# A change to a kernel

A Trainium2 kernel in Tile. Each change is traced through the code before it is run; then its result is given, and at the end why.

## The inputs

From the reference program:

~~~python
D_MODEL = 1024
BATCH = 1
SEQ = 1024
DEPTH = 2
BLOCK = 128
A_HEADS = 8
A_HEAD_DIM = 64
A_WIDTH = A_HEADS * A_HEAD_DIM
DILATED = ((128, 1), (512, 4), (2048, 16))
B_WIDTH = D_MODEL - A_WIDTH
SCONV_WIDTH = 3
IN_SPLITS = (A_WIDTH, A_WIDTH, A_WIDTH, B_WIDTH, B_WIDTH, B_WIDTH)
IN_WIDTH = sum(IN_SPLITS)
RET_HEADS = 4
RET_KDIM = D_MODEL // RET_HEADS
RET_VDIM = 2 * D_MODEL // RET_HEADS
RET_CHUNK = 128
ROPE_BASE = 10000.0
D_FF = 2816
FFN_CONV_WIDTH = 3
EPS = 1e-6
N_EVEN = (DEPTH + 1) // 2
N_ODD = DEPTH // 2
kernel_name = "hybrid_dilated_shortconv_retention_trunk"
_drawn_inputs = setup_inputs
def setup_inputs(seed: int = 0) -> dict:
    key = jax.random.key(seed)
    ks = jax.random.split(key, 24)
    nrm = lambda k, shape, s: jax.random.normal(k, shape, jnp.float32) * s
    gain = lambda k, shape: 1.0 + 0.02 * jax.random.normal(k, shape, jnp.float32)
    D = D_MODEL
    return {
        "x": jax.random.normal(ks[0], (BATCH, SEQ, D), jnp.float32),
        "even_norm": gain(ks[1], (N_EVEN, D)),
        "even_w_in": nrm(ks[2], (N_EVEN, D, IN_WIDTH), D ** -0.5),
        "even_q_gain": gain(ks[3], (N_EVEN, A_HEAD_DIM)),
        "even_k_gain": gain(ks[4], (N_EVEN, A_HEAD_DIM)),
        "even_sconv_w": nrm(ks[5], (N_EVEN, SCONV_WIDTH, B_WIDTH), SCONV_WIDTH ** -0.5),
        "even_w_out": nrm(ks[6], (N_EVEN, A_WIDTH + B_WIDTH, D), (A_WIDTH + B_WIDTH) ** -0.5),
        "odd_norm": gain(ks[7], (N_ODD, D)),
        "ret_wq": nrm(ks[8], (N_ODD, D, RET_HEADS * RET_KDIM), D ** -0.5),
        "ret_wk": nrm(ks[9], (N_ODD, D, RET_HEADS * RET_KDIM), D ** -0.5),
        "ret_wv": nrm(ks[10], (N_ODD, D, RET_HEADS * RET_VDIM), D ** -0.5),
        "ret_wg": nrm(ks[11], (N_ODD, D, RET_HEADS * RET_VDIM), D ** -0.5),
        "ret_gn_gain": gain(ks[12], (N_ODD, RET_HEADS, RET_VDIM)),
        "ret_wo": nrm(ks[13], (N_ODD, RET_HEADS * RET_VDIM, D), (RET_HEADS * RET_VDIM) ** -0.5),
        "ffn_norm": gain(ks[14], (DEPTH, D)),
        "ffn_w_up": nrm(ks[15], (DEPTH, D, 2 * D_FF), D ** -0.5),
        "ffn_conv_w": nrm(ks[16], (DEPTH, FFN_CONV_WIDTH, 2 * D_FF), FFN_CONV_WIDTH ** -0.5),
        "ffn_w_down": nrm(ks[17], (DEPTH, D_FF, D), D_FF ** -0.5),
    }
def setup_inputs(seed=0):
    import zlib
    import numpy as np
    out = dict(_drawn_inputs(seed))
    spreads = {}
    factors = {'even_q_gain': 8.0,
     'even_k_gain': 8.0,
     'odd_norm': 3.258,
     'ret_gn_gain': 6.847,
     'ffn_norm': 2.822}
    for name, (base, spread) in spreads.items():
        noise = np.random.default_rng([zlib.crc32(name.encode()), seed]).standard_normal(out[name].shape)
        drawn = base * np.exp(spread * noise) if base else spread * noise
        out[name] = __import__('jax').numpy.asarray(drawn.astype(out[name].dtype))
    for name, factor in factors.items():
        out[name] = (out[name] * factor).astype(out[name].dtype)
    return out
~~~

## The kernel

This version passes the check below. Parts that the changes do not touch are left out, as marked.

~~~python
from itertools import chain
import numpy as np
import concourse.bass as bass
import concourse.tile as tile
from concourse import mybir
F32 = mybir.dt.float32
F32R = mybir.dt.float32r
AF = mybir.ActivationFunctionType
ALU = mybir.AluOpType
P = 128
T = 1024
D = 1024
NT = T // P
KT = D // P
HALF = 512
DFF = 2816
NFF = DFF // P
AH = 8
EPS = 1e-6
RAW = 5
HL = 7
KH = NFF // 2
AHEAD = 2
LOADS = 4
FILL = (1, 2)
PLAN = "s0 q0 s1 q1 r0 t0 s2 q2 c0 r1 t1 s3 q3 c1 r2 t2 c2 r3 h4 t3 c3 h4"
PLAN_LATE = "t0 c0 s2 q2 t1 s3 q3 c1 r2 t2 c2 r3 t3 h4 c3 h4"
PLAN_DOWN = (
    "a0 d2 a1 d2 a2 d2 a3 d5 A0 A1 b0 b1 B0 B1",
    "d3 t0 c0 d3 t1 c1 d3 h1 d2 b2 A2 B2 b3 h1 t2 c2 h2 A3 B3 t3 c3 h4",
)
SFILL = ((1, 1, 2), (1, 0, 2))
OFILL = ((0, 1, 1, 0), (1, 1, 1, 0))
PAIRS = (((0, 2), (1, 3), (4, 6), (5, 7)), ((0, 4), (1, 5), (2, 6), (3, 7)))
ORDER = tuple(t for p in PAIRS[0] for t in p)
PASSES = ((0, 0), (0, 1), (1, 0))
def _constants():
    ident = np.eye(P, dtype=np.float32)
    delta = np.arange(P)[:, None] - (np.arange(T)[None, :] - (T - P))
# ... lines 40 to 42 left out
    mask = np.where(count > 0, np.log(np.maximum(count, 1)), -1e30).astype(np.float32)
    tri = np.ones((P, HALF), np.float32)
    tri[:, :P] = np.triu(np.ones((P, P), np.float32))
    half = 128
    inv = np.float32(10000.0) ** (-np.arange(half, dtype=np.float32) / np.float32(half))
# ... lines 48 to 51 left out
    for h in range(4):
        lg = np.log1p(-(2.0 ** (-5.0 - h)))
        dq, dk = np.exp(lg * (t - HALF)), np.exp(lg * (HALF - t)) / 16.0
        for i, tab in enumerate((cos * dq, sin * dq, cos * dk, sin * dk)):
            for s in range(2):
                rot[h, s, :, i, :] = tab[:, s * HALF : (s + 1) * HALF]
    return {"c_ident": ident, "c_mask": mask, "c_tri": tri, "c_rot": rot}
def trunk(tc, a):
    nc = tc.nc
    act, dve, pool, pe, sync = nc.scalar, nc.vector, nc.gpsimd, nc.tensor, nc.sync
    PSUM = bass.MemoryType.PSUM
    uid = [0]
    def nm(s):
        uid[0] += 1
        return f"{s}_{uid[0]}"
    class Pool:
        def __init__(self, name, side="left", space=None):
            kw = {} if space is None else {"space": space}
            if space is None:
                kw["reuse_waits"] = "tile"
            self.cm = tc.tile_pool(name=nm(name), bufs=1, side=side, **kw)
            self.p = self.cm.__enter__()
        def tile(self, shape, tag, bufs=1, dt=F32):
            return self.p.tile(shape, dt, tag=tag, name=nm(tag), bufs=bufs)
        def close(self):
            self.cm.__exit__(None, None, None)
    def psum_pool(name):
        return Pool(name, space=PSUM)
    def f(ap):
        return ap.bitcast(F32)
    def split(hi, lo, src, eng=None):
        act.copy(hi, src)
        (eng or pool).tensor_tensor(lo, src, f(hi), ALU.subtract)
    cp = Pool("cp")
    wp = Pool("wp")
    xp = Pool("xp")
    sm = Pool("sm")
    ident = cp.tile([P, P], "ident")
    mhalf = cp.tile([P, 8], "mhalf")
    cols = cp.tile([P, 30], "cols")
    qgain = cp.tile([P, 1], "qgain")
    xb = xp.tile([P, NT, D], "xb")
    def load(src, n=512):
        raw = wp.tile([P, 512], "raw", RAW)
        sync.dma_start(out=raw if n == 512 else raw.rearrange("p (a n) -> p a n", n=n), in_=src)
        return raw
    def hilo(src, into=None, eng=None):
        hl = wp.tile([P, 2, 512], "hl", HL, F32R) if into is None else into
        split(hl[:, 0, :], hl[:, 1, :], src, eng)
        return hl
    def col_block(w, c0, half):
        return load(w[half * 512 : (half + 1) * 512, c0 : c0 + P].rearrange("(a p) n -> p a n", p=P), P)
    def row_block(w, r, c0):
        return load(w[r * P : (r + 1) * P, c0 : c0 + 512])
    def w_cols(w, c0):
        b = [hilo(col_block(w, c0, i)) for i in range(2)]
        return lambda s, k: b[k // 4][:, s, (k % 4) * P : (k % 4 + 1) * P]
    def w_rows(w, r):
        return [hilo(row_block(w, r, hf * 512)) for hf in range(2)]
    def rsqrt_mean(out, ss, n, width):
        pool.tensor_scalar(out, ss, 1.0 / n, EPS, ALU.mult, ALU.add)
        pool.tensor_tensor(out, out, mhalf[:, :width], ALU.pow)
    def row_gains(g, parts):
        for i, t in enumerate(parts):
            sync.dma_start(out=t, in_=g[0:1, i * HALF : (i + 1) * HALF].to_broadcast([P, HALF]))
        return parts
    def inverse_rms(xt, junk):
        ss = sm.tile([P, 1], "ss", 4)
        act.activation(junk, xt, AF.Square, accum_out=ss)
        r = sm.tile([P, 1], "rr", 8)
        rsqrt_mean(r, ss, D, 1)
        return r
    def normed(xt, r, g, xn):
        for i in range(2):
            cs = slice(i * HALF, (i + 1) * HALF)
            dve.scalar_tensor_tensor(xn[:, cs], xt[:, cs], r, g[i], ALU.mult, ALU.mult)
        return xn
    def turn(xn, h, bank):
        pt = bank()
        for k in range(4):
            pe.transpose(pt[:, k * P : (k + 1) * P], xn[:, (4 * h + k) * P : (4 * h + k + 1) * P], ident)
        return pt.rearrange("p (k t) -> p k t", k=4)
    def combine(n, pts, xc, t12, t34):
        ts = slice(n * P, (n + 1) * P)
        b11, b12, b21, b22 = pts
        t1, t2, t3, t4 = (
            t[:, i * HALF : (i + 1) * HALF].rearrange("p (k t) -> p k t", k=4) for t in (t12, t34) for i in range(2)
        )
        def put(b, src, eng):
            split(xc[b][:, 0, :, ts], xc[b][:, 1, :, ts], src, eng)
        act.copy(t4, b12)
# ... lines 143 to 151 left out
    def strassen(w, c1, c2, xc, fp, banks, out, spare=None, lay=0):
        np_ = len(banks)
        width = HALF // np_
        subs = {11: pool, 12: pool, 22: pool} if np_ == 1 else {}
        def product(u, hl, b, first=True):
            for k in range(4):
                for i, (ws, xs) in enumerate(PASSES):
                    pe.matmul(
                        u, hl[:, ws, k * P : (k + 1) * P], xc[b][:, xs, k, cols_],
                        start=(first and k == 0 and i == 0), stop=(k == 3 and i == 2), skip_group_check=True,
                    )
        def half(u, i):
            if lay:
                return u.rearrange("p (b a t) -> p b a t", a=2, b=2)[:, i, ps_ : ps_ + 2 // np_, :]
            return u.rearrange("p (a b t) -> p a b t", a=2, b=2)[:, ps_ : ps_ + 2 // np_, i, :]
        def v(u):
            return u.rearrange("p (a t) -> p a t", t=256)
        def s_tile():
            return fp.tile([P, 512], "s", 3)
        hl = {}
        def weights(name, src, into=None):
            if name not in hl:
                hl[name] = hilo(src, into, subs.get(name, dve))
        for n, bank in enumerate(banks):
            cols_, ps_ = slice(n * width, (n + 1) * width), n
            if n == 0:
# ... lines 178 to 188 left out
                u1, u2 = fp.tile([P, T], "u", 4), fp.tile([P, T], "u", 4)
# ... lines 190 to 226 left out
    def sweep(lhs, ws, tiles, bank, after=None):
        n = len(ws)
        for t in tiles:
            for hf in range(2):
                o = bank()
                for j in range(n):
                    for i, (ls, w) in enumerate(PASSES):
                        pe.matmul(
                            o, lhs[j](ls, t), ws[j][hf][:, w, :],
                            start=(j == 0 and i == 0), stop=(j == n - 1 and i == 2),
                        )
                xs = xb[:, t, hf * 512 : (hf + 1) * 512]
                dve.tensor_tensor(xs, xs, o, ALU.add)
            if after:
                after(t)
            yield
    def run(gen):
        for _ in gen:
            pass
    xtp = Pool("xtp")
    xT = xtp.tile([P, 2, KT, T], "xT", dt=F32R)
    vp = Pool("vp")
    vf = vp.tile([P, NT, HALF], "vf")
    np_ = Pool("nrm", "right")
    w_in = a["even_w_in"][0]
    def load_x(t):
        sync.dma_start(out=xb[:, t, :], in_=a["x"][0, t * P : (t + 1) * P, :])
    load_x(0)
    sync.dma_start(out=ident, in_=a["c_ident"])
    g0 = row_gains(a["even_norm"][0:1], [np_.tile([P, HALF], f"g{i}") for i in range(2)])
    load_x(1)
    r0 = np_.tile([P, P], "r0")
# ... lines 259 to 270 left out
    def sconv(k, j):
        return cols[:, 4 * k + j : 4 * k + j + 1]
    def gncol(h, j):
        return cols[:, 12 + 4 * h + j : 13 + 4 * h + j]
    ps = psum_pool("ps1")
    def n_bank():
        return ps.tile([P, 512], "n", 4)
    def n_rows(t):
        xn = np_.tile([P, D], "xn", 2)
        return normed(xb[:, t, :], inverse_rms(xb[:, t, :], xn), g0, xn)
# ... lines 281 to 293 left out
    dve.tensor_scalar(qgain, cols[:, 28:29], cols[:, 29:30], 0.125, ALU.mult, ALU.mult)
    def natural(w, c0, half, banks):
        for k in range(KT):
            hl = early.pop(0) if early else hilo(row_block(w, k, c0))
            for t in range(4):
                t0 = (half * 4 + t) * P
                for i, (xs, ws) in enumerate(PASSES):
                    pe.matmul(
                        banks[t], xT[:, xs, k, t0 : t0 + P], hl[:, ws, :],
                        start=(k == 0 and i == 0), stop=(k == KT - 1 and i == 2),
                    )
    flip = [0]
    def four_banks():
        flip[0] ^= 1
        return [ps.tile([P, 512], "nu"[flip[0]], 4) for _ in range(4)]
    xq = xb.rearrange("p (c two) d -> p c two d", two=2)
    for isk in (1, 0):
        for half in range(2):
            banks = four_banks()
            natural(w_in, 512 * isk, half, banks)
            for t in range(4):
                tt = half * 4 + t
                sq = np_.tile([P, 512], "sq", 2)
                act.activation(sq, banks[t], AF.Square)
                ss = np_.tile([P, AH], "ss8", 4)
                dve.tensor_reduce(ss, sq.rearrange("p (h d) -> p h d", h=AH), mybir.AxisListType.X, ALU.add)
                r = np_.tile([P, AH], "rr8", 4)
# ... lines 321 to 327 left out
    for half in range(2):
# ... lines 329 to 336 left out
    msk = tp.tile([P, T], "msk")
    sync.dma_start(out=msk, in_=a["c_mask"])
    def halves(w, c0):
        hl = w_cols(w, c0)
        for hf in range(2):
            u = ps.tile([P, 512], "u", 2)
            for k in range(KT):
                for i, (ws, xs) in enumerate(PASSES):
                    pe.matmul(
                        u, hl(ws, k), xT[:, xs, k, hf * 512 : (hf + 1) * 512],
                        start=(k == 0 and i == 0), stop=(k == KT - 1 and i == 2),
                    )
                yield None
            yield slice(hf * 512, (hf + 1) * 512), u
    def gated_conv(c):
        z = tp.tile([P, T], "z")
# ... lines 353 to 368 left out
    def softmax(qk, qb, fill):
        probs = [], []
        for i in (2 * qb, 2 * qb + 1):
            nk = (i + 1) * P
            pr_ = [tp.tile([P, T], "p", 6) for _ in range(2)]
            mx = [None, None]
            for k0 in range(0, nk, 512):
                n = min(512, nk - k0)
                sp = [ps.tile([P, 512], "s", 3) for _ in range(2)]
# ... lines 378 to 384 left out
                for h in range(2):
                    m2 = tp.tile([P, 1], "mx", 8)
                    dve.tensor_tensor_reduce(
                        pr_[h][:, k0 : k0 + n], sp[h][:, :n], msk[:, T - nk + k0 : T - nk + k0 + n], 1.0,
                        -3e38 if mx[h] is None else mx[h], ALU.add, ALU.max, m2,
                    )
                    mx[h] = m2
                fill(1)
            for h in range(2):
                ng = tp.tile([P, 1], "ng", 4)
                dve.tensor_scalar(ng, mx[h], -1.0, None, ALU.mult)
                dn = tp.tile([P, 1], "dn", 4)
                act.activation(pr_[h][:, :nk], pr_[h][:, :nk], AF.Exp, bias=ng, accum_out=dn)
                rd = tp.tile([P, 1], "rd", 4)
                dve.reciprocal(rd, dn)
                dve.tensor_scalar(pr_[h][:, :nk], pr_[h][:, :nk], rd, None, ALU.mult)
                probs[h].append(pr_[h])
        return probs
    def weigh(probs, vh, st, head, qb, fill):
        h0 = head * 64
        pv = ps.tile([P, 256], "pv")
        def product(ph, blocks):
            for kb, col, n in blocks:
                for s in range(2):
                    pe.matmul(
                        pv[:, 256 - n :], vh[:, kb, head].rearrange("p s d -> p (s d)"),
                        ph[:, s, col : col + n], start=(kb == 0 and s == 0), stop=(kb == 2 * qb + 1 and s == 1),
                    )
        held = None
        for kg in range(qb + 1):
            pt = ps.tile([P, 512], "pt", 2)
            last = kg == qb
            blocks = []
            for kb, col, qs in ((2 * kg, 0, (0, 1)), (2 * kg + 1, 256, (1,) if last else (0, 1))):
                for n, q in enumerate(qs):
                    pe.transpose(pt[:, col + n * P : col + (n + 1) * P], probs[q][:, kb * P : (kb + 1) * P], ident)
                blocks.append((kb, col, len(qs) * P))
            w = 384 if last else 512
            ph = tp.tile([P, 2, 512], "ph", 2, dt=F32R)
            act.copy(ph[:, 0, :w], pt[:, :w])
            dve.tensor_tensor(ph[:, 1, :w], pt[:, :w], f(ph[:, 0, :w]), ALU.subtract)
            if held is not None:
                product(*held)
            held = ph, blocks
# ... lines 429 to 431 left out
        tmp = tp.tile([64, 256], "pvt", 2)
        act.copy(tmp, pv[64:128, :])
        dve.tensor_tensor(st[h0 : h0 + 64, qb * 256 : (qb + 1) * 256], pv[0:64, :], tmp, ALU.add)
    def heads(pr, fill):
        qk = tp.tile([P, 2, 2, T], "qk", dt=F32R)
        for half in range(2):
            for s in (1, 0):
                pt = ps.tile([P, 512], "pt", 2)
                for t in range(4):
                    tt = half * 4 + t
                    pe.transpose(pt[:, t * P : (t + 1) * P], xb[:, 2 * pr + s, tt * P : (tt + 1) * P], ident)
                hs = slice(half * 512, (half + 1) * 512)
                if s == 0:
                    act.mul(qk[:, s, 0, hs], pt, qgain)
                    dve.scalar_tensor_tensor(qk[:, s, 1, hs], pt, qgain, f(qk[:, s, 0, hs]), ALU.mult, ALU.subtract)
                else:
                    act.copy(qk[:, s, 0, hs], pt)
                    dve.tensor_tensor(qk[:, s, 1, hs], pt, f(qk[:, s, 0, hs]), ALU.subtract)
                fill(1)
        return qk
    def values(pr):
        vh = tp.tile([P, NT, 2, 2, 64], "vh", dt=F32R)
        vs = vf[:, :, pr * P : (pr + 1) * P].rearrange("p t (h d) -> p t h d", h=2)
        act.copy(vh[:, :, :, 0, :], vs)
        dve.tensor_tensor(vh[:, :, :, 1, :], vs, f(vh[:, :, :, 0, :]), ALU.subtract)
        return vh
    w_out = a["even_w_out"][0]
    mix = {}
    def gather(js, into, src=None):
        for j in js:
            hl = into.tile([P, 2, T], "h" if j == 6 else f"ab{j}", dt=F32R)
            split(hl[:, 0, :], hl[:, 1, :], xb[:, j, :] if src is None else src, dve if j in (1, 5, 0, 6) else None)
            mix[j] = hl
            if src is None:
                load_x(j)
    def project(js, tiles, bank, after=None):
        return sweep(
            [lambda s, t, h=mix[j]: h[:, s, t * P : (t + 1) * P] for j in js],
            [w_rows(w_out, (j // 2) + (4 if j % 2 else 0)) for j in js], tiles, bank, after,
        )
    def u_bank():
        return ps.tile([P, 512], "u", 2)
    def filler():
        for c in range(4):
            while at["heads"] <= c:
                yield
            yield from gated_conv(c)
        while at["values"] < 4 or at["pairs"] < 3:
            yield
        vp.close()
        xtp.close()
        mix["mp"] = Pool("mp")
        mix["ab"] = Pool("ab")
        gather((1, 3, 5, 7, 0, 2, 4), mix["ab"])
        for js in ((1, 3), (5, 7)):
            for _ in project(js, (1, 3, 5, 7, 0, 2, 4, 6), u_bank):
                yield from (None,) * 4
    steps = filler()
    def fill(n):
        for _ in range(n):
            next(steps, None)
    units = [(pr, qb) for pr in range(4) for qb in range(4)]
    st3 = tp.tile([P, T], "st3")
    at = {"heads": 1, "values": 1, "pairs": 0}
    qk, vh = heads(0, lambda n: None), values(0)
    held = softmax(qk, 0, lambda n: None)
    for n, (pr, qb) in enumerate(units):
        probs = held
        out = st3 if pr == 3 else xb[:, 2 * pr, :]
        fill(FILL[0])
        weigh(probs[0], vh, out, 0, qb, fill)
        if n + 1 < len(units):
            pr2, qb2 = units[n + 1]
            if pr2 != pr:
# ... lines 506 to 511 left out
        weigh(probs[1], vh, out, 1, qb, fill)
        if n + 1 < len(units) and pr2 != pr:
            vh = values(pr2)
            at["values"] += 1
            at["pairs"] += 1
    run(steps)
    mp = mix["mp"]
    gather((6,), mp, st3)
    tp.close()
    ps.close()
    ps = psum_pool("ps3")
    def o_bank():
        return ps.tile([P, 512], "o", 4)
    def b_bank():
        return ps.tile([P, 512], "b", 4)
    for js in ((0, 2), (4,)):
        run(project(js, ORDER, o_bank))
    mix["ab"].close()
    wk = Pool("wk")
    xcp = {}
    def open_xc():
        for b in (2, 5, 3, 4, 6, 1, 0):
            xcp[b] = Pool("xc", "right")
    def close_xc(*parts):
        for b in parts:
            xcp[b].close()
    def xc_tiles():
        return [xcp[b].tile([P, 2, 4, HALF], "xc", dt=F32R) for b in range(7)]
    open_xc()
    def u_tile():
        return mp.tile([P, T], "u", 4)
    def h_tile():
        return mp.tile([P, 2, T], "h", dt=F32R)
    class Norming:
        def __init__(self, g, lay=0):
            self.g = row_gains(g, [wk.tile([P, HALF], "g", 2) for _ in range(2)])
            self.pairs = PAIRS[lay]
            self.r, self.rows, self.pts = {}, {}, {}
        def play(self, plan, xc=None, sweep=None, head=None):
            for what, n in plan.split():
                n = int(n)
                if what in "sdh":
                    for _ in range(2 if what == "s" else n):
                        next(head if what == "h" else sweep)
                elif what in "qab":
                    for i in {"q": (0, 1), "a": (0,), "b": (1,)}[what]:
                        t = self.pairs[n][i]
                        self.r[t] = inverse_rms(xb[:, t, :], wk.tile([P, T], "s", 3, mybir.dt.bfloat16))
                elif what in "rAB":
                    for i in {"r": (0, 1), "A": (0,), "B": (1,)}[what]:
                        t = self.pairs[n][i]
                        self.rows[t] = normed(xb[:, t, :], self.r[t], self.g, u_tile())
                elif what == "t":
                    self.pts[n] = [turn(self.rows[t], h, b_bank) for h in range(2) for t in self.pairs[n]]
                else:
                    combine(n, self.pts[n], xc, u_tile(), u_tile())
    def first_block(w, c1, c2, xc, lay=0):
        us = []
        def spare():
            return h_tile().rearrange("p s (a n) -> p (s a) n", a=2)[:, :2, :]
        return strassen(w, c1, c2, xc, Both, (o_bank, b_bank), us, spare, lay), us
    class Both:
        @staticmethod
        def tile(shape, tag, bufs):
            return (mp if tag == "u" else wk).tile(shape, tag, bufs)
    xc = xc_tiles()
    nrm = Norming(a["ffn_norm"][0:1])
    head = first_block(a["ffn_w_up"][0], 0, NFF * P, xc)
    nrm.play(PLAN, xc, project((6,), ORDER, o_bank), head[0])
    dp = Pool("dp", space=bass.MemoryType.DRAM)
    hs = dp.tile([NFF, P, T], "hs")
    ts = dp.tile([KH, P, HALF], "ts")
    def down_steps(w):
        left, right, kept = {}, {}, {}
        pools = [Pool("qa")]
        count = [0]
        def rows(j, k):
            if len(pools) == 1 and k == 3:
                close_xc(6, 4, 3, 5, 2)
                pools.append(Pool("qb"))
            t = pools[-1].tile([P, T], "h", 6 if k < 3 else 2 * KH - 6)
            sync.dma_start(out=t, in_=hs[j * KH + k])
            return t
        def raw():
            return wp.tile([P, HALF], "raw", RAW)
        def rhs(i, j, k):
            return row_block(w, i * KH + k, j * HALF)
        def hl_tile():
            count[0] += 1
            if count[0] % 5 < 3:
                return wp.tile([P, 2, 512], "hl", HL, F32R)
            return mp.tile([P, 2, 512], "u", 4, F32R)
        def both(src, eng=dve):
            return hilo(src, hl_tile(), eng)
        def s_tile():
            return wk.tile([P, HALF], "s", 3)
        def add(o, x, y, op):
            dve.tensor_tensor(o, x, y, op)
            return o
        def load_12(k):
            left[k], right[k] = rows(0, k), rows(1, k)
            return rhs(0, 0, k), rhs(1, 0, k)
        def make_12(k, b11, b21):
            a11, a21, a12, a22 = (t[k][:, i * HALF : (i + 1) * HALF] for t in (left, right) for i in range(2))
            p1 = both(a11), both(b11)
            s1 = kept[k] = pools[k >= 3].tile([P, HALF], "s1", 3 if k < 3 else KH - 3)
            add(s1, a21, a22, ALU.add)
            p2 = both(a12), both(b21)
            add(a21, a11, a21, ALU.subtract)
            return [p1, p2]
        def load_56(k):
            return rhs(0, 0, k), rhs(0, 1, k), rhs(1, 1, k)
        def make_56(k, b11, b12, b22):
            a11, s1 = left[k][:, :HALF], kept[k]
            t1 = add(s_tile(), b12, b11, ALU.subtract)
            p5 = both(s1), both(t1)
            add(s1, s1, a11, ALU.subtract)
            t2 = add(a11, b22, t1, ALU.subtract)
            return [p5, (both(s1), both(t2))]
        def load_37(k):
            return rhs(1, 1, k), rhs(0, 1, k)
        def make_37(k, b22, b12):
            a12, s3 = right[k][:, :HALF], left[k][:, HALF:]
            s4 = add(a12, a12, kept[k], ALU.subtract)
            p3 = both(s4), both(b22)
            t3 = add(s_tile(), b22, b12, ALU.subtract)
            return [p3, (both(s3), both(t3))]
        def quarter(src):
            hl = hl_tile()
            split(hl[:, 0, :256], hl[:, 1, :256], src, dve)
            return hl
        def load_4(k):
            return (rhs(1, 0, k),)
        def make_4(k, b21):
            t4 = left[k][:, :HALF]
            add(t4, b21, t4, ALU.subtract)
            p4 = quarter(right[k][:, HALF : HALF + 256]), both(t4)
            act.dma_start(out=ts[k], in_=t4)
            return [p4]
        def load_4b(k):
            t4, a22 = raw(), raw()
            sync.dma_start(out=t4, in_=ts[k])
            sync.dma_start(out=a22[:, :256], in_=hs[KH + k, :, HALF + 256 : T])
            return t4, a22
        def make_4b(k, t4, a22):
            return [(quarter(a22[:, :256]), both(t4))]
        x, y = [o_bank() for _ in range(4)], [b_bank() for _ in range(4)]
        def product(l, r, banks, cols, start, stop):
            for o, c in zip(banks, cols):
                for i, (ls, ws) in enumerate(PASSES):
                    pe.matmul(
                        o, l[:, ls, c * P : (c + 1) * P], r[:, ws, :],
                        start=(start and i == 0), stop=(stop and i == 2), skip_group_check=True,
                    )
        def evict(banks, t0, j):
            for n, o in enumerate(banks):
                c = xb[:, t0 + n, j * HALF : (j + 1) * HALF]
                dve.tensor_tensor(c, c, o, ALU.add)
        four, two = range(4), range(2)
        groups = (
            (load_12, make_12, [(x, four, True), (y, four, True)], [(y, 0, 0), (x, 0, 0)]),
            (load_56, make_56, [(y, four, True), (x, four, False)], [(y, 4, 1), (x, 0, 1)]),
            (load_37, make_37, [(y, four, False), (x, four, False)], [(y, 0, 1), (x, 4, 1)]),
            (load_4, make_4, [(x[:2], two, False)], [(x[:2], 4, 0)]),
            (load_4b, make_4b, [(x[2:], two, False)], [(x[2:], 6, 0)]),
        )
        steps = [(g, k) for g in range(len(groups)) for k in range(KH)]
        loaded, made = {}, {}
        for n in range(-LOADS, len(steps)):
            m = n + LOADS
            if m < len(steps):
                g, k = steps[m]
                loaded[m] = groups[g][0](k)
            m = n + AHEAD
            if 0 <= m < len(steps):
                g, k = steps[m]
                made[m] = groups[g][1](k, *loaded.pop(m))
            if n >= 0:
                g, k = steps[n]
                for (l, r), (banks, cols, start) in zip(made.pop(n), groups[g][2]):
                    product(l, r, banks, cols, start and k == 0, k == KH - 1)
                if k == KH - 1:
                    for e in groups[g][3]:
                        evict(*e)
                if (g, k) == (3, KH - 1):
                    for p in pools[::-1]:
                        p.close()
            yield
    def ffn(l, xc, head, lay, tail):
        w_up, w_down = a["ffn_w_up"][l], a["ffn_w_down"][l]
        cc = wk.tile([P, 132], "cc")
        cw = a["ffn_conv_w"][l].rearrange("k (j c) -> k j c", c=P)
        def conv_columns():
            rows = u_tile()
            sync.dma_start(out=rows[:88, :P], in_=cw[0:2].rearrange("k j c -> (k j) c"))
            sync.dma_start(out=rows[:44, P : 2 * P], in_=cw[2])
            pc = o_bank()
            pe.transpose(pc[:, :88], rows[:88, :P], ident[:88, :88])
            pe.transpose(pc[:, 88:132], rows[:44, P : 2 * P], ident[:44, :44])
            dve.tensor_copy(cc, pc[:, :132])
        def wcol(k, j):
            return cc[:, 44 * k + j : 44 * k + j + 1]
        def conv(j, us):
            cs = u_tile(), u_tile()
            for jj, u, c in ((NFF + j, us[1], cs[1]), (j, us[0], cs[0])):
                act.mul(c, u, wcol(2, jj))
                for d in (1, 2):
                    dve.scalar_tensor_tensor(c[:, d:], u[:, :-d], wcol(2 - d, jj), c[:, d:], ALU.mult, ALU.add)
            act.activation(cs[0], cs[0], AF.Silu)
            dve.tensor_tensor(cs[0], cs[0], cs[1], ALU.mult)
            return cs[0]
        held = []
        def store():
            for j, h in held:
                act.dma_start(out=hs[j], in_=h)
            held.clear()
        done = [0]
        def advance(n):
            for _ in range(n):
                next(d[0])
            done[0] += n
        def until(g):
            advance(LOADS + g * KH - done[0])
        d = []
        for j in range(NFF):
            us = head[1] if j == 0 else []
            steps = head[0] if j == 0 else strassen(
                w_up, j * P, (NFF + j) * P, xc, Both, ((o_bank, b_bank)[j % 2],), us, lay=lay
            )
            for n, _ in enumerate(steps):
                if n == 2:
                    store()
                if j == NFF - 1 and n >= 3:
                    if n == 3:
                        close_xc(0, 1)
                        d.append(down_steps(w_down))
                    advance(1)
            if j == 0:
                conv_columns()
            held.append((j, conv(j, us)))
        advance(2)
        store()
        tail(until, d[0])
    nxt = {}
    def to_ret(until, down):
        until(3)
        nrm = Norming(a["odd_norm"][0:1], 1)
        nrm.play(PLAN_DOWN[0], sweep=down)
        open_xc()
        nxt["xc"] = xc_tiles()
        nxt["head"] = first_block(a["ret_wq"][0], 0, P, nxt["xc"], 1)
        nrm.play(PLAN_DOWN[1], nxt["xc"], down, nxt["head"][0])
    ffn(0, xc, head, 0, to_ret)
    scr = dp.tile([48, P, T], "scr")
    xc = nxt["xc"]
    pairs = []
    for h in range(4):
        for name, n in (("ret_wq", 2), ("ret_wk", 2), ("ret_wv", 4), ("ret_wg", 4)):
            pairs += [(a[name][0], (h * n + i) * P, name == "ret_wg") for i in range(0, n, 2)]
    def fetch(t, h, i, n, half):
        ts = slice(half * HALF, (half + 1) * HALF)
        sync.dma_start(out=t, in_=scr[h * 12 + i : h * 12 + i + n, :, ts].rearrange("a p t -> p a t"))
        return t
    def table(t, h, half, s):
        sync.dma_start(out=t, in_=a["c_rot"][h, half, :, 2 * s : 2 * s + 2, :])
        return t
    def pair_tile():
        return u_tile().rearrange("p (a t) -> p a t", a=2)
    def fetch_q(h, half):
        q = f(h_tile()).rearrange("p s (a t) -> p s a t", a=2)
        return table(q[:, 0], h, half, 0), fetch(q[:, 1], h, 0, 2, half)
    def fetch_k(h, half):
        return table(rt[0].tile([P, 2, HALF], "tab"), h, half, 1), fetch(pair_tile(), h, 2, 2, half)
    rt = {}
    wo = a["ret_wo"][0]
    def rotate(s, tab, raw):
        u0, u1, cs, sn = raw[:, 0, :], raw[:, 1, :], tab[:, 0, :], tab[:, 1, :]
        dst = rt[1].tile([P, 2, 2, HALF], f"qk{s}", dt=F32R)
        r = rt[0].tile([P, 2, HALF], "kf") if s else pair_tile()
        for i in range(2):
            t = wk.tile([P, HALF], "s", 3)
            dve.tensor_tensor(t, u1, (sn, cs)[i], ALU.mult)
            dve.tensor_tensor(r[:, i, :], u0, (cs, sn)[i], ALU.mult)
            (dve if i == s else pool).tensor_tensor(r[:, i, :], r[:, i, :], t, (ALU.subtract, ALU.add)[i])
        split(dst[:, 0], dst[:, 1], r, dve if s else pool)
        return dst, r
    def values_h(vt, bank=b_bank):
        v = rt[2].tile([P, 2, 4, HALF], "v", dt=F32R)
        for t in range(4):
            pt = bank()
            for c in range(4):
                pe.transpose(pt[:, c * P : (c + 1) * P], vt[:, c, t * P : (t + 1) * P], ident)
            act.copy(v[:, 0, t, :], pt)
            dve.tensor_tensor(v[:, 1, t, :], pt, f(v[:, 0, t, :]), ALU.subtract)
        return v
    SOFF = (0, 512, 896, 1152)
    def scores(q, k):
        sT = rt[3].tile([P, 2, 1280], "sT", dt=F32R)
        for j in range(4):
# ... lines 811 to 818 left out
            t = wk.tile([P, HALF], "s", 3)
            dve.tensor_tensor(t[:, :n], b[:, :n], unit0["tri"][:, :n], ALU.mult)
            split(sT[:, 0, SOFF[j] : SOFF[j] + n], sT[:, 1, SOFF[j] : SOFF[j] + n], t[:, :n], (pool, dve)[j % 2])
        return sT
    def key_rows(kf):
        kn = rt[3].tile([P, 4, HALF], "ky", dt=F32R).rearrange("p t (s d) -> p t s d", s=2)
        for t in range(4):
            pt = b_bank()
            for d in range(2):
                pe.transpose(pt[:, d * P : (d + 1) * P], kf[:, d, t * P : (t + 1) * P], ident)
            act.copy(kn[:, t, 0, :], pt[:, :256])
            dve.tensor_tensor(kn[:, t, 1, :], pt[:, :256], f(kn[:, t, 0, :]), ALU.subtract)
        return kn
    def first_state(kn, v):
        pd = [o_bank(), o_bank()]
        for t in range(4):
            for d in range(2):
# ... lines 836 to 840 left out
        st = rt[3].tile([P, 2, 2, HALF], "st", dt=F32R)
        for d in range(2):
            act.copy(st[:, 0, d, :], pd[d])
            dve.tensor_tensor(st[:, 1, d, :], pd[d], f(st[:, 0, d, :]), ALU.subtract)
        return st
    def outputs(half, q, v, sT, st):
        y = f(rt[3].tile([P, 4, HALF], "ky", dt=F32R))
        for t in range(4):
# ... lines 849 to 852 left out
            for n, (l, r) in enumerate(terms):
                for i, (ls, rs) in enumerate(PASSES):
                    pe.matmul(
                        o, l[:, ls, :], r[:, rs, :], start=(n == 0 and i == 0), stop=(n == len(terms) - 1 and i == 2)
                    )
            bs, mv, r = rt[3].tile([P, 6], "bs", 2), rt[3].tile([P, 2], "mv", 2), sm.tile([P, 1], "rr", 8)
            dve.bn_stats(bs, o)
            dve.bn_aggr(mv, bs)
            rsqrt_mean(r, mv[:, 1:2], 1, 1)
            dve.tensor_scalar(y[:, t, :], o, mv[:, 0:1], r, ALU.subtract, ALU.mult)
            fill(OFILL[half][t])
        return y
    def gated(h, y, gt, last):
        yT = [yp.tile([P, 2, 2, HALF], "ya", dt=F32R)]
        yT.append(
            h_tile().rearrange("p s (c t) -> p s c t", c=2) if last else yp.tile([P, 2, 2, HALF], "yb", dt=F32R)
        )
        for c in range(4):
            pt = b_bank()
            for t in range(4):
                pe.transpose(pt[:, t * P : (t + 1) * P], y[:, t, c * P : (c + 1) * P], ident)
            dve.scalar_tensor_tensor(gt[:, c, :], pt, gncol(h, c), gt[:, c, :], ALU.mult, ALU.mult)
            d = yT[c // 2][:, :, c % 2]
            split(d[:, 0], d[:, 1], gt[:, c, :], (pool, dve)[c % 2])
        return yT
    def wo_sweep(half, h, yT, g, tiles, after=None):
        def lhs(j):
            return lambda s, t: yT[g][:, s, j, (t - 4 * half) * P : (t - 4 * half + 1) * P]
        return sweep(
            [lhs(j) for j in range(2)], [w_rows(wo, h * 4 + 2 * g + j) for j in range(2)], tiles, o_bank, after
        )
    def fetch_v(h, half):
        return fetch(rt[0].tile([P, 4, HALF], "vt"), h, 4, 4, half)
    def fetch_g(h, half):
        return fetch(rt[3].tile([P, 4, HALF], "gt"), h, 8, 4, half)
    unit0 = {}
    def last_block(steps):
        raw_q = fetch_q(0, 0)
        raw_k = fetch(pair_tile(), 0, 2, 2, 0)
        yield next(steps)
        close_xc(0)
        rt[0] = Pool("rt0")
        unit0["v"] = fetch_v(0, 0)
        unit0["tri"] = rt[0].tile([P, HALF], "tri")
        sync.dma_start(out=unit0["tri"], in_=a["c_tri"])
        yield next(steps)
        close_xc(1)
        rt[1] = Pool("rt1")
        unit0["q"] = rotate(0, *raw_q)
        unit0["k"] = rotate(1, table(rt[0].tile([P, 2, HALF], "tab"), 0, 0, 1), raw_k)
        yield next(steps)
        close_xc(6)
        rt[2] = Pool("rt2")
        unit0["vs"] = values_h(unit0["v"], o_bank)
        yield from steps
        close_xc(4, 3, 5, 2)
        rt[3] = Pool("rt3")
    for n, (w, c0, gate) in enumerate(pairs):
        us = [] if n else nxt["head"][1]
        steps = strassen(w, c0, c0 + P, xc, Both, ((b_bank, o_bank)[n % 2],), us, lay=1) if n else nxt["head"][0]
        run(steps if n + 1 < len(pairs) else last_block(steps))
        for i, u in enumerate(us):
            if gate:
                act.activation(u, u, AF.Silu)
            act.dma_start(out=scr[2 * n + i], in_=u)
    yp = Pool("yp")
    units = [(h, half) for h in range(4) for half in range(2)]
    (q, _), (k, kf) = unit0["q"], unit0["k"]
    v, gt = unit0["vs"], fetch_g(0, 0)
    steps = iter(())
    for n, (h, half) in enumerate(units):
        more = n + 1 < len(units)
        sT = scores(q, k)
        fill(SFILL[half][0])
# ... lines 927 to 937 left out
            v = values_h(vt)
        if more:
            run(steps)
        else:
            fill(2)
        yT = gated(h, y, gt, not more)
        if not more:
            run(steps)
            nrm = Norming(a["ffn_norm"][1:2])
            nrm.play("q0 r0 q1 r1")
        if more:
            gt = fetch_g(*units[n + 1])
            tiles = range(4 * half, 4 * half + 4)
            steps = chain(*[wo_sweep(half, h, yT, g, tiles) for g in range(2)])
    run(wo_sweep(half, h, yT, 0, ORDER[4:]))
    for p in (yp, rt[3], rt[2], rt[1], rt[0]):
        p.close()
    open_xc()
    xc = xc_tiles()
    head = first_block(a["ffn_w_up"][1], 0, NFF * P, xc)
    nrm.play(PLAN_LATE, xc, wo_sweep(half, h, yT, 1, ORDER[4:]), head[0])
    def to_out(until, down):
        def put(t, cs=slice(0, D)):
            sync.dma_start(out=a["out"][0, t * P : (t + 1) * P, cs], in_=xb[:, t, cs])
        until(3)
        next(down)
        next(down)
        for t in range(4):
            put(t)
            next(down)
        for t in (6, 7):
            put(t, slice(HALF, D))
        for _ in range(5):
            next(down)
        next(down)
        next(down)
        for t in (4, 5):
            put(t)
        run(down)
        for t in (6, 7):
            put(t, slice(0, HALF))
    ffn(1, xc, head, 0, to_out)
    for p in (ps, dp, wk, mp, sm, xp, wp, cp):
        p.close()
_INS = [
# ... lines 983 to 986 left out
def kernel(**inputs):
# ... lines 988 to 991 left out
    for name, v in [(n, inputs[n]) for n in _INS] + list(_constants().items()):
        v = np.ascontiguousarray(v)
        arrays[f"in_{name}"] = v
        aps[name] = nc.dram_tensor(f"in_{name}", v.shape, mybir.dt.from_np(v.dtype), kind="ExternalInput").ap()
    aps["out"] = nc.dram_tensor("out_0", (1, T, D), F32, kind="ExternalOutput").ap()
# ... lines 997 to 1001 left out
~~~

## The check

Each version is built for the chip and then run in the instruction-level simulator with its race detector on. The run must end, and the outputs must be finite and agree with the reference within bounds. A version can fail by a data race, a semaphore race, a deadlock, NaN or inf, wrong values, a read of memory that it has not written, or a refusal by the build. The simulator fills memory that was never written with NaN and refuses most reads of bytes that still belong to an earlier tile. Tile gives a tile its slot at its first write; tiles of one tag take their slots in the order in which the code first writes them, while other ready work may be reordered; a deadlock over slots is found when the kernel is built. The race detector takes semaphore waits and drains, with what follows from them, as order. Queue order serves between TensorE's matmuls and transposes, except in the row-tile case below; on another engine it does not order a compute instruction's write after an earlier compute instruction's read, whatever the distance. It also counts as data races, when nothing orders them, two engines on one PSUM bank and 32-partition quadrant, reads included; two matmuls from different row tiles of one tiling mode into one bank and quadrant; and two Pool instructions in which different Q7 cores both read or both write the same 16 partitions, the cores being counted from each operand's start partition. A wait on an engine's compute instruction covers its earlier compute instructions. Most reads of SBUF or PSUM bytes last written under another tensor's name are refused, padding included.

## Change 1, to the kernel above

~~~diff
--- before.py
+++ after.py
@@ -23,11 +23,11 @@
 AHEAD = 2
 LOADS = 4
 FILL = (1, 2)
-PLAN = "s0 q0 s1 q1 r0 t0 s2 q2 c0 r1 t1 s3 q3 c1 r2 t2 c2 r3 h4 t3 c3 h4"
-PLAN_LATE = "t0 c0 s2 q2 t1 s3 q3 c1 r2 t2 c2 r3 t3 h4 c3 h4"
+PLAN = "s0 q0 s1 q1 r0 t0 s2 q2 c0 r1 s3 q3 t1 c1 h1 r2 t2 h1 c2 r3 h1 t3 h1 c3 h4"
+PLAN_LATE = "d1 t0 d1 c0 r1 d1 t1 d1 c1 d2 q2 h1 r2 d1 t2 d1 q3 h1 c2 r3 h1 t3 h1 c3 h4"
 PLAN_DOWN = (
-    "a0 d2 a1 d2 a2 d2 a3 d5 A0 A1 b0 b1 B0 B1",
-    "d3 t0 c0 d3 t1 c1 d3 h1 d2 b2 A2 B2 b3 h1 t2 c2 h2 A3 B3 t3 c3 h4",
+    "a0 d2 a1 d2 a2 d2 a3 d2 A0 d3 b0 b1 B0 A1 B1",
+    "d1 t0 d1 c0 d4 t1 c1 d3 h1 d2 b2 A2 B2 b3 h1 t2 c2 h2 A3 B3 t3 c3 h4",
 )
 SFILL = ((1, 1, 2), (1, 0, 2))
 OFILL = ((0, 1, 1, 0), (1, 1, 1, 0))
@@ -459,14 +459,18 @@
     mix = {}
     def gather(js, into, src=None):
         for j in js:
-            hl = into.tile([P, 2, T], "h" if j == 6 else f"ab{j}", dt=F32R)
-            split(hl[:, 0, :], hl[:, 1, :], xb[:, j, :] if src is None else src, dve if j in (1, 5, 0, 6) else None)
+            if j == 4:
+                hl = [mix["mp"].tile([P, T], "u", 5, F32R) for _ in range(2)]
+            else:
+                t = into.tile([P, 2, T], "h" if j == 6 else f"ab{j}", dt=F32R)
+                hl = [t[:, s, :] for s in range(2)]
+            split(*hl, xb[:, j, :] if src is None else src, dve if j in (1, 5, 0, 6) else None)
             mix[j] = hl
             if src is None:
                 load_x(j)
     def project(js, tiles, bank, after=None):
         return sweep(
-            [lambda s, t, h=mix[j]: h[:, s, t * P : (t + 1) * P] for j in js],
+            [lambda s, t, h=mix[j]: h[s][:, t * P : (t + 1) * P] for j in js],
             [w_rows(w_out, (j // 2) + (4 if j % 2 else 0)) for j in js], tiles, bank, after,
         )
     def u_bank():
@@ -524,8 +528,7 @@
         return ps.tile([P, 512], "o", 4)
     def b_bank():
         return ps.tile([P, 512], "b", 4)
-    for js in ((0, 2), (4,)):
-        run(project(js, ORDER, o_bank))
+    run(project((0, 2), ORDER, o_bank))
     mix["ab"].close()
     wk = Pool("wk")
     xcp = {}
@@ -539,7 +542,7 @@
         return [xcp[b].tile([P, 2, 4, HALF], "xc", dt=F32R) for b in range(7)]
     open_xc()
     def u_tile():
-        return mp.tile([P, T], "u", 4)
+        return mp.tile([P, T], "u", 5)
     def h_tile():
         return mp.tile([P, 2, T], "h", dt=F32R)
     class Norming:
@@ -573,11 +576,11 @@
     class Both:
         @staticmethod
         def tile(shape, tag, bufs):
-            return (mp if tag == "u" else wk).tile(shape, tag, bufs)
+            return u_tile() if tag == "u" else wk.tile(shape, tag, bufs)
     xc = xc_tiles()
     nrm = Norming(a["ffn_norm"][0:1])
     head = first_block(a["ffn_w_up"][0], 0, NFF * P, xc)
-    nrm.play(PLAN, xc, project((6,), ORDER, o_bank), head[0])
+    nrm.play(PLAN, xc, project((4, 6), ORDER, o_bank), head[0])
     dp = Pool("dp", space=bass.MemoryType.DRAM)
     hs = dp.tile([NFF, P, T], "hs")
     ts = dp.tile([KH, P, HALF], "ts")
@@ -600,7 +603,7 @@
             count[0] += 1
             if count[0] % 5 < 3:
                 return wp.tile([P, 2, 512], "hl", HL, F32R)
-            return mp.tile([P, 2, 512], "u", 4, F32R)
+            return mp.tile([P, 2, 512], "u", 5, F32R)
         def both(src, eng=dve):
             return hilo(src, hl_tile(), eng)
         def s_tile():
@@ -629,32 +632,35 @@
             t2 = add(a11, b22, t1, ALU.subtract)
             return [p5, (both(s1), both(t2))]
         def load_37(k):
-            return rhs(1, 1, k), rhs(0, 1, k)
-        def make_37(k, b22, b12):
+            return rhs(1, 1, k), rhs(0, 1, k), rhs(1, 0, k)
+        def make_37(k, b22, b12, b21):
             a12, s3 = right[k][:, :HALF], left[k][:, HALF:]
             s4 = add(a12, a12, kept[k], ALU.subtract)
             p3 = both(s4), both(b22)
             t3 = add(s_tile(), b22, b12, ALU.subtract)
-            return [p3, (both(s3), both(t3))]
-        def quarter(src):
-            hl = hl_tile()
-            split(hl[:, 0, :256], hl[:, 1, :256], src, dve)
+            p7 = both(s3), both(t3)
+            t4 = left[k][:, :HALF]
+            add(t4, b21, t4, ALU.subtract)
+            act.dma_start(out=ts[k], in_=t4)
+            return [p3, p7]
+        pair = []
+        def quarter(src, k):
+            if k % 2 == 0:
+                pair.append(wp.tile([P, 2, 512], "hl", HL, F32R))
+            hl = pair[-1][:, :, k % 2 * 256 : k % 2 * 256 + 256]
+            split(hl[:, 0, :], hl[:, 1, :], src, dve)
             return hl
         def load_4(k):
-            return (rhs(1, 0, k),)
-        def make_4(k, b21):
-            t4 = left[k][:, :HALF]
-            add(t4, b21, t4, ALU.subtract)
-            p4 = quarter(right[k][:, HALF : HALF + 256]), both(t4)
-            act.dma_start(out=ts[k], in_=t4)
-            return [p4]
+            return ()
+        def make_4(k):
+            return [(quarter(right[k][:, HALF : HALF + 256], k), hilo(left[k][:, :HALF], None, dve))]
         def load_4b(k):
             t4, a22 = raw(), raw()
             sync.dma_start(out=t4, in_=ts[k])
             sync.dma_start(out=a22[:, :256], in_=hs[KH + k, :, HALF + 256 : T])
             return t4, a22
         def make_4b(k, t4, a22):
-            return [(quarter(a22[:, :256]), both(t4))]
+            return [(quarter(a22[:, :256], k), hilo(t4, None, dve))]
         x, y = [o_bank() for _ in range(4)], [b_bank() for _ in range(4)]
         def product(l, r, banks, cols, start, stop):
             for o, c in zip(banks, cols):
@@ -676,14 +682,15 @@
             (load_4b, make_4b, [(x[2:], two, False)], [(x[2:], 6, 0)]),
         )
         steps = [(g, k) for g in range(len(groups)) for k in range(KH)]
-        loaded, made = {}, {}
+        loaded, made, made_to = {}, {}, [-1]
         for n in range(-LOADS, len(steps)):
             m = n + LOADS
             if m < len(steps):
                 g, k = steps[m]
                 loaded[m] = groups[g][0](k)
-            m = n + AHEAD
-            if 0 <= m < len(steps):
+            while made_to[0] < min(n + AHEAD + (n >= 3 * KH), len(steps) - 1):
+                made_to[0] += 1
+                m = made_to[0]
                 g, k = steps[m]
                 made[m] = groups[g][1](k, *loaded.pop(m))
             if n >= 0:
@@ -863,21 +870,23 @@
             fill(OFILL[half][t])
         return y
     def gated(h, y, gt, last):
-        yT = [yp.tile([P, 2, 2, HALF], "ya", dt=F32R)]
-        yT.append(
-            h_tile().rearrange("p s (c t) -> p s c t", c=2) if last else yp.tile([P, 2, 2, HALF], "yb", dt=F32R)
-        )
+        if last:
+            t = h_tile()
+            yT = [t[:, :, i * HALF : (i + 1) * HALF] for i in range(2)]
+            yT += [u_tile().bitcast(F32R).rearrange("p (s t) -> p s t", s=2) for _ in range(2)]
+        else:
+            t = [yp.tile([P, 2, 2, HALF], f"y{i}", dt=F32R) for i in range(2)]
+            yT = [t[c // 2][:, :, c % 2] for c in range(4)]
         for c in range(4):
             pt = b_bank()
             for t in range(4):
                 pe.transpose(pt[:, t * P : (t + 1) * P], y[:, t, c * P : (c + 1) * P], ident)
             dve.scalar_tensor_tensor(gt[:, c, :], pt, gncol(h, c), gt[:, c, :], ALU.mult, ALU.mult)
-            d = yT[c // 2][:, :, c % 2]
-            split(d[:, 0], d[:, 1], gt[:, c, :], (pool, dve)[c % 2])
+            split(yT[c][:, 0], yT[c][:, 1], gt[:, c, :], (pool, dve)[c % 2])
         return yT
     def wo_sweep(half, h, yT, g, tiles, after=None):
         def lhs(j):
-            return lambda s, t: yT[g][:, s, j, (t - 4 * half) * P : (t - 4 * half + 1) * P]
+            return lambda s, t: yT[2 * g + j][:, s, (t - 4 * half) * P : (t - 4 * half + 1) * P]
         return sweep(
             [lhs(j) for j in range(2)], [w_rows(wo, h * 4 + 2 * g + j) for j in range(2)], tiles, o_bank, after
         )
@@ -893,7 +902,7 @@
         close_xc(0)
         rt[0] = Pool("rt0")
         unit0["v"] = fetch_v(0, 0)
-        unit0["tri"] = rt[0].tile([P, HALF], "tri")
+        unit0["tri"] = wk.tile([P, HALF], "g", 2)
         sync.dma_start(out=unit0["tri"], in_=a["c_tri"])
         yield next(steps)
         close_xc(1)
@@ -944,18 +953,17 @@
         if not more:
             run(steps)
             nrm = Norming(a["ffn_norm"][1:2])
-            nrm.play("q0 r0 q1 r1")
+            nrm.play("q0 r0 q1")
         if more:
             gt = fetch_g(*units[n + 1])
             tiles = range(4 * half, 4 * half + 4)
             steps = chain(*[wo_sweep(half, h, yT, g, tiles) for g in range(2)])
-    run(wo_sweep(half, h, yT, 0, ORDER[4:]))
     for p in (yp, rt[3], rt[2], rt[1], rt[0]):
         p.close()
     open_xc()
     xc = xc_tiles()
     head = first_block(a["ffn_w_up"][1], 0, NFF * P, xc)
-    nrm.play(PLAN_LATE, xc, wo_sweep(half, h, yT, 1, ORDER[4:]), head[0])
+    nrm.play(PLAN_LATE, xc, chain(*[wo_sweep(half, h, yT, g, ORDER[4:]) for g in range(2)]), head[0])
     def to_out(until, down):
         def put(t, cs=slice(0, D)):
             sync.dma_start(out=a["out"][0, t * P : (t + 1) * P, cs], in_=xb[:, t, cs])
~~~

### Trace

1. Hunks in order.
- PLAN, PLAN_LATE and PLAN_DOWN: order of sweep, norm, turn, combine and head steps.
- gather/project: `mix[4]` becomes two mp "u" tiles; all mix entries become lists of halves.
- The `(4,)` sweep joins `(6,)` in PLAN, after `mix["ab"].close()`.
- mp "u" goes from 4 to 5 slots (u_tile, Both, hl_tile, gather).
- down_steps: t4 is made in make_37 (a third raw); quarters share one "hl" tile per two k; make_4 and make_4b use wp "hl" only; makes run 3 ahead from n=33.
- gated(last): yT lives in "h" and two "u" tiles; the index becomes `2 * g + j`.
- tri: from rt0 to wk "g".
- The last unit plays no r1; both last wo sweeps move behind the pool closes.

2. Space in bytes. cp 512+32+128+32=704; wp 5·2048+7·4096=38912; xp 32768; sm 12·32=384; mp 5·4096+8192=28672; wk 4096+6144+544=10784. Sum 112224. Seven xc of 16384 give 114688, total 226912. Is that under the limit? The attention phase, unchanged, holds 704+38912+32768+384+65536+16384=154688. Its printed tp tiles add msk 4096, z 4096, p 24576, scalars 640, ph 8192, pvt 2048, qk 16384, vh 8192 and st3 4096, which is 72320: together 227008. The old code already needs more than 226912, and 224 KiB is 229376. The new peak fits.

3. Other phases. mp+ab: 28672+6·8192=77824, in place of vf+xT at 81920. qa: 24576+6144=30720 in the 32768 of xc 0 and 1. qb: 16·4096+8·2048=81920, exactly five xc. rt0 without tri: tab 4096+vt 8192+kf 4096=16384, exactly the closed xc 0. Retention: 112224+16384+16384+16384+about 35000+16384 is well below.

4. `mix[4]`. gather runs after `mix["mp"] = Pool("mp")`, so the pool exists. `split(*hl, xb[:, j, :], ...)` writes both [P,T] F32R tiles; the sweep reads `h[s][:, t*P:...]`. Its source row 4 was complete under the unchanged `at["pairs"] < 3` gate, and load_x(4) follows the split. The tiles survive the ab close, being in mp. j=6 uses the same list form. Closed.

5. PLAN. s0..s3 give 8 sweep steps for 8 tiles, and each q follows its s. Heads: 1+1+1+1+4=8, as before. Can head steps read xc columns not yet combined? first_block has two banks of width 256: bank 0 covers columns 0:256, written by c0 and c1; bank 1 needs c2 and c3. The old plan put four heads before c3 and four after; the new one has the first after c1, four before c3, four after. The yields inside strassen are left out, but that split is kept. "u" slots: mix4 takes 2, r0 2, c0 needs one free plus one released by t0; r1 takes the spare and one c0 frees. u1 and u2 come after s3. No cycle.

6. PLAN_DOWN. Part 0 d's: 2+2+2+2+3=11. until(3) ran n=-4..32, so 11 more reach n=43, where qa and qb close before open_xc. A0 reads xb row 0: its left half was evicted in group 0, its right in groups 1 and 2. b0 and b1 (rows 4 and 5) stand after all 11. Part 1 d's: 1+1+4+3+2=11, then b2 (row 6). c0 and c1 precede the first h1. Held u: A0,B0,A1,B1 is 4 of 5, and make_4 no longer takes "u". Fine.

7. t4 in make_37. make_56 left `t2` in `left[k][:, :HALF]`, and `both(t2)` reads it there. make_37(k) comes 11 steps later, writes b21−t2 in place, then stores ts[k]. s3 is the other half. make_4 reads the same half: same value as formerly. load_4b(k) reads ts[k] at n=40+k; the store was traced at about n=20+k, and Tile tracks the DRAM tile. The three raws per step match load_56's three with 5 slots; a load waiting for a slot waits on an earlier make whose inputs are earlier on the queue.

8. Make loop. n=-2: bound 0, makes 0. n=32: up to 34. n=33: bound 36, makes 35 and 36; loads reached 37. n=52: bound 54, all made. n=54 makes nothing. Every `loaded.pop(m)` has m ≤ n+4. load_4 returns `()`, make_4(k) takes none.

9. Quarter pairs. `k % 2 * 256` is 0 or 256. k=10 opens a tile whose second half stays unwritten; product reads only c=0,1 of the 256-wide slice, and k=0 of 4b opens a new one. Live "hl" before product n: at k=1 they are pair0,h1,pair2,h2,h3,pair4,h4=7; at k=0, 6; at n=41, pair8,h8,h9,pair10,h10,pair0',h0'=7. That is HL exactly. At the first h1 of part 1, pair8,h9,pair10,h10 are held by steps 53 and 54; those matmuls need no new slot, so they can go ahead of a head waiting for "hl".

10. Last gated. `t[:, :, i*HALF:...]` is [P,2,512]; the u tiles, bitcast to F32R, give the same shape. split writes hi and lo through F32R views before the matmuls read them. lhs(j) takes yT[2g+j], matching c. None lies in yp or rt, so closing those before the sweeps is harmless; gt's reads were traced before.

11. PLAN_LATE d's: 1+1+1+1+2+1+1=8, for chain 4+4 over tiles 4,6,5,7. q2 (4,6) comes after d 6, q3 (5,7) after d 8. Tiles 0..3 finished with `run(steps)`. Heads: four after c1 and before c3, then four. "h" frees after sweep step 4; the head starts after 6.

12. Is there a slot cycle? "u": yT2,yT3 are held to step 8; with r2a and r2b that is 4 of 5, so t2 need not wait for step 8. Step 8 needs weights already split and "o" banks, none from t2, so there is no true cycle. Step 6's correction of order also leaves "o": how many banks strassen holds across a yield is left out. In PLAN_DOWN its first step already coexists with x[2:] holding two.

13. tri in "g": the two earlier tiles were last read by B3, before last_block. The final Norming's second g takes tri's slot after the last `scores`, which precedes gated. Step 2 counted it.

14. Weighing. Counts, values and space close. The riskiest access is yT[2], yT[3] in "u" across PLAN_LATE, closed by step 8 of the sweep depending on nothing behind t2; a doubt over unseen strassen bank and slot holding remains. Forecast: it passes.

Verdict before the run: it passes the check (chance of passing: 83 in 100).

### Result

The version passed the check. It also gave the right result on a Trainium2 chip.

## Why change 1 passed

A near version deadlocked:

~~~text
DeadlockException: Deadlock detected!
Tile g_3302_17296 (needed by I-17298, InstDMACopy from kernel.py::116) is waiting for a slot of tag 'g' of pool 'wk_1089' (bufs=2); all of that tag's slots are held by g_2623_14010, g_3301_17295.
Tile gt_2707_14446 (needed by I-14447, InstDMACopy from kernel.py::780) is waiting for a slot of tag 'gt' of pool 'rt3_2645' (bufs=1); all of that tag's slots are held by gt_2647_14182.
Tile raw_2800_14872 (needed by I-14873, InstDMACopy from kernel.py::96) is waiting for a slot of tag 'raw' of pool 'wp_2' (bufs=5); all of that tag's slots are held by raw_2722_14483, raw_2792_14852, raw_2794_14857, raw_2796_14862, raw_2798_14867.
[cut]
~~~

From that version to this one:

~~~diff
--- before.py
+++ after.py
@@ -876,5 +876,6 @@
             yT += [u_tile().bitcast(F32R).rearrange("p (s t) -> p s t", s=2) for _ in range(2)]
         else:
-            yT = [yp.tile([P, 2, 2, HALF], f"y{i}", dt=F32R)[:, :, c] for i in range(2) for c in range(2)]
+            t = [yp.tile([P, 2, 2, HALF], f"y{i}", dt=F32R) for i in range(2)]
+            yT = [t[c // 2][:, :, c % 2] for c in range(4)]
         for c in range(4):
             pt = b_bank()
~~~

The easiest place to break is the ordinary branch of `gated`. Its four column views must come from two storage tiles, since `yp.tile` defaults to `bufs=1` for each of the tags `y0` and `y1`. The passing code calls it once per tag, in `t = [yp.tile(... f"y{i}" ...) for i in range(2)]`, and `t[c // 2][:, :, c % 2]` only takes views.

The near version called `yp.tile` inside `for i in range(2) for c in range(2)`, so each tag got two tiles in one unit. The first is held for `wo_sweep`, which is traced after `gated` and sums both columns of its `g` into one bank. The second needs the same slot before that sweep can finish, so the slot never frees.

The message fits. The next unit's `gt_2707_14446` waits for `gt_2647_14182`, likely the first unit's, whose remaining columns cannot be split. `g_3302_17296` waits behind `g_2623_14010`, likely `tri`, which later `scores` still need. Five `raw` tiles are stuck as well. The printed part names no `y0` or `y1` tile, but the only lines that differ are these.

The deciding rule, one live tile per slot, comes from the code's `bufs=1` and from the slot rule in the check. The last unit's `h_tile` and two `u_tile` calls lie in the other branch.

The trace in hindsight. The forecast was right. No single step decided it: steps 2 to 13 closed space, plan counts, the make loop and the slots. The branch where the near version deadlocked was never examined for slots: step 10 covers only the last unit, and step 3 merely sums `yp` at 16384 bytes, which presumes one slot per tag.

False, step 12: "Step 6's correction of order". Step 6 corrects nothing. False, step 1: "both last wo sweeps move behind the pool closes". The sweep for `g` 1 already ran there, in `nrm.play(PLAN_LATE, ...)`; only the sweep for `g` 0 moves.

Steps 5 and 12 leaned on left-out `strassen` lines for yields, banks and slots. The pass settles their doubt for the build: no slot cycle over "u" or "o". The near version's wait on `g_2623_14010` fits step 13's account of `tri` and the final `Norming`.

To carry over. When a change rewrites tiles into a list of views, count how often the `tile()` call itself runs per tag against its `bufs`, and check whether the first tile can be released before the second is first written.
